# A change to a kernel

A Trainium2 kernel in raw Bass. Each change is traced through the code before it is run; then its result is given, and at the end why.

## The inputs

From the reference program:

~~~python
D_MODEL = 1024
BATCH = 1
SEQ = 512
DEPTH = 2
CTX_LEN = 256
GRID_W = 64
HEAD_DIM = 64
N_HEADS_A = (D_MODEL // 2) // HEAD_DIM
N_KV_A = N_HEADS_A // 4
GQA_GROUP = N_HEADS_A // N_KV_A
WINDOW = 128
BLOCK = 128
BAND = BLOCK + 2 * WINDOW
CONV_CH = D_MODEL // 4
CONV_W = 3
DIFF_DIM = 32
N_HEADS_C = (D_MODEL // 4) // (2 * DIFF_DIM)
N_EXPERTS = 16
EXPERT_FF = D_MODEL
CAPACITY_FACTOR = 2
ROPE_THETA = 10000.0
EPS = 1e-6
NEG_INF = -1e30
A_Q = N_HEADS_A * HEAD_DIM
A_KV = N_KV_A * HEAD_DIM
C_QK = N_HEADS_C * 2 * DIFF_DIM
C_V = N_HEADS_C * 2 * DIFF_DIM
PROJ_SPLITS = (A_Q, A_KV, A_KV, CONV_CH, CONV_CH, CONV_CH, C_QK, C_QK, C_V)
PROJ_DIM = A_Q + 2 * A_KV + 3 * CONV_CH + 2 * C_QK + C_V
MIX_DIM = A_Q + CONV_CH + C_V
kernel_name = 'hybrid_parallel_heads_ec_moe_dit'
_drawn_inputs = setup_inputs
def setup_inputs(seed: int = 0) -> dict:
    key = jax.random.key(seed)
    ks = jax.random.split(key, 20)
    D = D_MODEL
    f32 = jnp.float32
    def nrm(k, shape, s):
        return jax.random.normal(k, shape, f32) * s
    return {
        'x': nrm(ks[0], (BATCH, SEQ, D), 1.0),
        'c': nrm(ks[1], (BATCH, D), 1.0),
        'ctx': nrm(ks[2], (BATCH, CTX_LEN, D), 1.0),
        'c_ctx': nrm(ks[3], (D,), 1.0),
        'w_ada': nrm(ks[4], (DEPTH, D, 6 * D), 0.5 * D ** -0.5),
        'b_ada': nrm(ks[5], (DEPTH, 6 * D), 0.02),
        'norm1': 1.0 + nrm(ks[6], (DEPTH, D), 0.02),
        'norm2': 1.0 + nrm(ks[7], (DEPTH, D), 0.02),
        'w_in': nrm(ks[8], (DEPTH, D, PROJ_DIM), D ** -0.5),
        'w_out': nrm(ks[9], (DEPTH, MIX_DIM, D), MIX_DIM ** -0.5),
        'attn_sink': nrm(ks[10], (DEPTH, N_HEADS_A), 0.5),
        'conv_w': nrm(ks[11], (DEPTH, CONV_W, CONV_CH), CONV_W ** -0.5),
        'diff_lambda': nrm(ks[12], (DEPTH, 4, DIFF_DIM), 0.1),
        'diff_subln': 1.0 + nrm(ks[13], (DEPTH, 2 * DIFF_DIM), 0.02),
        'router': nrm(ks[14], (DEPTH, D, N_EXPERTS), D ** -0.5),
        'w_gate': nrm(ks[15], (DEPTH, N_EXPERTS, D, EXPERT_FF), D ** -0.5),
        'w_up': nrm(ks[16], (DEPTH, N_EXPERTS, D, EXPERT_FF), D ** -0.5),
        'w_down': nrm(ks[17], (DEPTH, N_EXPERTS, EXPERT_FF, D), EXPERT_FF ** -0.5),
        'norm_final': 1.0 + nrm(ks[18], (D,), 0.02),
    }
def setup_inputs(seed=0):
    import zlib
    import numpy as np
    out = dict(_drawn_inputs(seed))
    spreads = {}
    factors = {'norm1': 5.367,
     'norm2': 6.235,
     'attn_sink': 8.0,
     'diff_subln': 190.915,
     'norm_final': 23.819,
     'diff_lambda': 2.739}
    for name, (base, spread) in spreads.items():
        noise = np.random.default_rng([zlib.crc32(name.encode()), seed]).standard_normal(out[name].shape)
        drawn = base * np.exp(spread * noise) if base else spread * noise
        out[name] = __import__('jax').numpy.asarray(drawn.astype(out[name].dtype))
    for name, factor in factors.items():
        out[name] = (out[name] * factor).astype(out[name].dtype)
    return out
~~~

## The kernel

This version passes the check below. Parts that the changes do not touch are left out, as marked.

~~~python
import math
from contextlib import ExitStack
import numpy as np
import concourse.bass as bass
from concourse import mybir
F32 = mybir.dt.float32
F32R = mybir.dt.float32r
BF16 = mybir.dt.bfloat16
U32 = mybir.dt.uint32
ALU = mybir.AluOpType
ACT = mybir.ActivationFunctionType
AX_X = mybir.AxisListType.X
AX_XY = mybir.AxisListType.XY
P = 128
# ... lines 15 to 20 left out
HEAD = 64
DIFF = 32
CAPACITY_FACTOR = 2
# ... lines 24 to 33 left out
        for axis in ((pos // GRID_W).astype(np.float32), (pos % GRID_W).astype(np.float32)):
# ... lines 35 to 52 left out
def build_program(nc, x, ctx, w_ada, w_adat, w_ahead, c_rows, w_in, w_out, router, w_gate, w_up, w_down, norm_final, small_in, rope, numbers, out):
    DEPTH, D = w_adat.shape[0], x.shape[2]
# ... lines 55 to 57 left out
    SEQ, CTX = x.shape[1], ctx.shape[1]
    NX, NC = SEQ // P, CTX // P
    NB = NX + NC
    T = NB * P
    KD = D // P
    NE = router.shape[3]
    F = w_gate.shape[5]
    KF = F // P
    CAPX, CAPC = CAPACITY_FACTOR * SEQ // NE, CAPACITY_FACTOR * CTX // NE
# ... lines 67 to 76 left out
    def sb(name, shape, dt=F32):
        return es.enter_context(nc.sbuf_tensor(name, shape, dt))
    def sem(name):
        return es.enter_context(nc.semaphore(name))
# ... lines 81 to 86 left out
    BIG = 7680
# ... lines 88 to 115 left out
    PADX, PADC = SEQ + 2, CTX + 2
# ... lines 117 to 125 left out
    o_h = [area(BIG + 5120 + D * n, 8, P) for n in range(2)]
# ... lines 127 to 148 left out
    hTs = [area(BIG + 5120 + 16 * CAP, 6, P), area(MOE1 + 16 * CAPX, 4, P)]
    LATE = [SLOT * n for n in range(6)]
    EXTRA = [LATE, [BIG + 11536 + SLOT * n for n in range(4)] + LATE[0:4] + [BIG + 9488]]
    EARLY = [0, 4]
    assert DEPTH == 2
    ident = sb("ident", [P, P])
# ... lines 155 to 157 left out
    LISTS = 80
    sel = sb("sel", [P, NE])
# ... lines 160 to 165 left out
    sink_rest = arena[:, LAMBDAS:LAMBDAS + 16]
    sink_piece = arena[:, LAMBDAS + 16:LAMBDAS + 24].bitcast(BF16)
    cs = sb("cs", [P, KD, 32])
    modrow = sb("modrow", [P, 512])
    lgpart = [modrow[:, P * n:P * n + P] for n in range(2)]
# ... lines 171 to 176 stand in the diff
    nlam = sb("nlam", [P, DEPTH])
    sublc = sb("sublc", [P, DEPTH])
    stat = sb("stat", [P, 3, NB])
    smx = sb("smx", [P, 3, 8])
    rout = sb("rout", [P, DEPTH, KD, 2 * NE])
    aff = sb("aff", [P, NB, NE])
    affm = sb("affm", [P, 2, NB])
    afft = sb("afft", [P, 2, 96])
    vals = sb("vals", [LISTS, CAPX])
    idx = sb("idx", [LISTS, CAPX], U32)
    vpad = sb("vpad", [LISTS, P])
    ipad = sb("ipad", [LISTS, P])
    high = sb("high", [P, 2 * NE])
# ... lines 190 to 192 left out
    spread = sb("spread", [P, 4])
    gT = sb("gT", [P, 2, NE])
# ... lines 195 to 202 left out
    psum = es.enter_context(nc.psum_tensor("psum", [P, 4096], F32))
    def bank(b, n=512, off=0):
        return psum[:, b * 512 + off:b * 512 + off + n]
# ... lines 206 to 254 left out
    def long_place(l, m):
# ... lines 256 to 261 left out
        at = EXTRA[l][x]
# ... lines 263 to 281 left out
        before = sum(len(range(u % LONG_SLOTS, LONG_UNITS, LONG_SLOTS)) for j in range(l))
# ... lines 283 to 293 left out
    s_rout = sem("router_loaded")
# ... lines 295 to 303 left out
    s_norm = [sem("norm_scales1"), sem("norm_scales2")]
# ... lines 305 to 318 left out
    def dlink(e, ins):
        chains["d"] += 1
        ins.then_inc(dch, 1)
        e.wait_ge(dch, chains["d"])
# ... lines 323 to 330 left out
    def nq(l):
        return NB if l < DEPTH - 1 else NX
# ... lines 333 to 358 left out
    def scored(st, x):
        s0 = scores_at(st, x)
        if st.kind == "W":
            return psum[:, s0:s0 + st.width]
        return psum[:, s0:s0 + 1024].rearrange("p (h k) -> p h k", h=2)[:, :, 0:half_keys(st)]
# ... lines 364 to 370 left out
    SQUARES_AT, SQUARE_CHUNKS = 1, 4
    def square_columns(l, c):
        n = nq(l) * P // 2
        return c % 2, slice(c // 2 * n, c // 2 * n + n), n
# ... lines 375 to 380 stand in the diff
        for j in range(6):
            cuts = (0, 3, 6, 8) if l == DEPTH - 1 and j < 4 else (0, 4, 8)
            plan += [(j, "main", range(a, b)) for a, b in zip(cuts, cuts[1:])]
        if l < DEPTH - 1:
# ... lines 385 to 389 left out
    def ends(ks):
        return len(ks) > 0 and ks[-1] == KD - 1
    def conv_results(l, i):
        return sum(ends(ks) for _, _, ks in conv_plan(l)[:max(i, 0)])
    def reader_before(l, i):
        mine = set(ATT[l][i].pt)
        return max([st.pair + 1 for st in ATT[l][:i] if mine & set(st.pt)], default=0)
    def list_groups(l):
# ... lines 398 to 403 stand in the diff
        s |= dict.fromkeys("pa pb".split(), NB - 1)
        s |= dict.fromkeys("rope ropeb".split(), NX)
        s |= dict.fromkeys("qe qde x1 ort orc oxn ot od oa lp lc lg".split(), n)
        s |= dict.fromkeys("S nm exp".split(), 16 * n)
# ... lines 408 to 413 left out
        s |= dict.fromkeys("asub aexp aff aT pad rows ri".split(), len(list_groups(l)))
# ... lines 415 to 417 left out
        both = l < DEPTH - 1
# ... lines 419 to 445 left out
    def stream(b):
        return 0 if b < NX else 1
    def lam_init(l):
        return 0.8 - 0.6 * math.exp(-0.3 * l)
    def row_x(l, t):
        return held[t] if l == DEPTH - 1 else o_x[t % 3]
    def row_n(l, t):
        return h_n[t % 2] if l == DEPTH - 1 else o_n[t % 2]
# ... lines 454 to 496 left out
    def _(sp):
# ... lines 498 to 508 left out
        for l in range(DEPTH):
            base = where[("exp", l)]
            while n < base:
# ... lines 512 to 518 left out
                if n == where[("winD", l)]:
                    sp.wait_ge(free, spent(where[("winC", l, 0)] + LONG_SLOTS) - RING + 1)
                    if l == 0:
                        sp.dma_start(long_slot(l, LONG_SLOTS),
                                     c_rows.rearrange("(a s) k -> a s k", a=1).broadcast_to([P, 2, D])).then_inc(s_crow, 16)
                    else:
                        sp.wait_ge(s_crd, 16)
                        sp.dma_start(c_row(l, 0), silu_row[0:1, :].broadcast_to([P, D])).then_inc(s_crow, 16)
# ... lines 527 to 541 left out
            def load_long(which, expert, m0):
                for q in range(4):
# ... lines 544 to 549 left out
                    if m == RING + EARLY[l]:
                        sp.wait_ge(free, spent(where[("wout", l)]) + 4)
                        if l < DEPTH - 1:
                            sp.wait_ge(*LS[l]("gl", 16))
                            sp.wait_ge(*LS[l]("ot", nq(l)))
# ... lines 555 to 570 left out
        sp.dma_start(fgain, norm_final.rearrange("(a n) -> a n", a=1).broadcast_to([P, D])).then_inc(s_nf, 16)
# ... lines 572 to 576 left out
    def _(pool):
# ... lines 578 to 603 left out
        for l in range(DEPTH):
# ... lines 605 to 637 left out
            for t in range(3):
                pool.dma_start(row_x(l, t), rows(t)).then_inc(L[f"ox{t % 3}"], 16)
            if l == DEPTH - 1:
                pool.wait_ge(*L("ox0", 16))
                pool.dma_start(row_x(l, 3), rows(3)).then_inc(L["ox0"], 16)
            else:
                pool.wait_ge(s_crd, 16)
                pool.dma_start(ahead_c, silu_row.rearrange("(a s) k -> a s k", a=1).broadcast_to([P, 2, D])
# ... lines 646 to 648 left out
            for t in range(nq(l)):
                if l < DEPTH - 1:
                    pool.wait_ge(*L("x1", t + 1))
                    pool.dma_start(res[toks(t), :], o_x[t % 3]).then_inc(L[f"stx{t % 3}"], 16)
                pool.wait_ge(*L("oxn", t + 1))
                pool.dma_start(xnd[toks(t), :], row_n(l, t)).then_inc(L[f"stn{t % 2}"], 16)
                if l < DEPTH - 1:
                    for u in (2 * t + 1, 2 * t + 2):
                        if AHEAD_SLOTS <= u < AHEAD_UNITS:
# ... lines 658 to 663 stand in the diff
            for j in range(2):
                pool.wait_ge(*L(f"stn{j}", 16 * len(range(j, NX, 2))))
            n_tok = CAP if l < DEPTH - 1 else CAPX
            if l == DEPTH - 1:
                pool.wait_ge(*L("lg", nq(l)))
                pool.dma_start(modrow[:], numbers.broadcast_to([P, SEQ])).then_inc(s_num, 16)
            pool.wait_ge(*L("ri", 1))
            plink(pool, pool.tensor_copy(gidx[0:CAPX, :], iT[0:CAPX, 0:1]))
            halves_of = res.rearrange("t (h n) -> (t h) n", h=2)
            quarters_of = res.rearrange("t (j n) -> (t j) n", j=4)
            def gather():
                pool.indirect_dma_start(out=xg[l][0:n_tok, :], out_offset=None, in_=xnd,
                                        in_offset=bass.IndirectOffsetOnAxis(ap=gidx[0:n_tok, 0:1], axis=0)
                                        ).then_inc(L["gat"], 16)
            if l < DEPTH - 1:
                pool.indirect_dma_start(out=xg[l][0:CAPX, :], out_offset=None, in_=xnd[0:SEQ, :],
                                        in_offset=bass.IndirectOffsetOnAxis(ap=gidx[0:CAPX, 0:1], axis=0)
# ... lines 681 to 683 left out
                pool.wait_ge(*L("ri", 2))
                pool.indirect_dma_start(out=xg[l][CAPX:CAP, :], out_offset=None, in_=xnd,
                                        in_offset=bass.IndirectOffsetOnAxis(ap=cidx[:, 0:1], axis=0)
# ... lines 687 to 717 left out
            pool.dma_start(ahead_no, numbers[:, 0:AHEAD * P].broadcast_to([P, AHEAD * P])).then_inc(s_ahead_no, 16)
# ... lines 719 to 754 left out
    def _(act):
        act.dma_start(lamr, small_in[:, SMALL:SMALL + LAMBDAS]).then_inc(s_lamr, 16)
        act.wait_ge(s_const, 1)
        act.dma_start(rout[:, :, :, 0:NE], router).then_inc(s_rout, 16)
# ... lines 759 to 764 left out
        for l in range(DEPTH):
# ... lines 766 to 775 left out
            for i in range(NB + 2):
                if i < NB:
                    t, s = i, stream(i)
                    act.wait_ge(s_norm[0], l + 1)
                    act.wait_ge(*L("nt", t + 1))
                    for k in range(4, 8):
                        ins = act.activation(hT[:, k, toks(t)], bank(1, P, (k - 4) * P), ACT.Identity,
                                             bias=mod[:, l, k, s:s + 1], scale=acol[:, l, 0, k, s:s + 1])
# ... lines 784 to 789 left out
                if 1 <= i <= NB:
# ... lines 791 to 805 left out
                    act.activation(v_sb[:, t, :], bank(kb, P, P), ACT.Copy).then_inc(L["kvc"], 1)
                if i >= 2:
                    t = i - 2
                    if t < nq(l):
                        act.wait_ge(*L("ta", t + 1))
                        act.activation(qT[:, :, toks(t)], bank(6).rearrange("p (a m) -> p a m", a=4), ACT.Copy,
                                       scale=HEAD ** -0.5).then_inc(L["qe"], 1)
# ... lines 813 to 834 left out
            def exponent(st, x):
# ... lines 836 to 842 left out
                act.activation(p, scored(st, x), ACT.Exp,
                               bias=smx[:, 0, u % 8:u % 8 + 1], accum_out=smx[:, 1, u % 8:u % 8 + 1]
                               ).then_inc(L["exp"], 1)
            for i in range(len(steps) + 2):
                j, part, ks = conv_piece(l, i - 1)
                if ends(ks) and j < 2:
                    act.wait_ge(*conv_done(l, j, part))
                    at, n = (1, SEQ) if part == "main" else (PADX + 1, CTX)
                    act.activation(upad[:, j, at:at + n], bank(6, n), ACT.Copy).then_inc(L["ce"], 1)
# ... lines 852 to 854 left out
                if i >= 2:
# ... lines 856 to 859 left out
                    for x, buf in enumerate(st.pt):
                        at, n = turned_at(st, x), len(st.blocks)
                        ins = act.activation(PT[buf][:, 0:n, :],
                                             psum[:, at:at + n * P].rearrange("p (a m) -> p a m", a=n), ACT.Copy)
                    ins.then_inc(L["c4"], 1)
            act.wait_ge(*L("dss", SQUARE_CHUNKS))
            for c in range(SQUARE_CHUNKS):
                cc, cols, _ = square_columns(l, c)
                act.activation(sqd[:, cc, cols], sqd[:, cc, cols], ACT.Sqrt, bias=eps[:]).then_inc(L["drt"], 1)
            act.wait_ge(s_norm[1], l + 1)
            for t in range(nq(l)):
                s = stream(t)
                if t == NX:
                    act.wait_ge(*L("asub", 1))
                    act.activation(aff[:, 0:NX, :], aff[:, 0:NX, :], ACT.Exp).then_inc(L["aexp"], 1)
                    act.activation(rootx[:], eps[:], ACT.Sqrt)
                act.wait_ge(*L("x1", t + 1))
                if t >= 2:
                    act.wait_ge(*L("ot", t - 1))
                    act.wait_ge(*L(f"stn{t % 2}", 16 * (t // 2)))
# ... lines 880 to 896 stand in the diff
                act.activation(lgpart[t % 2], bank(7, P, P * (t % 2)), ACT.Copy).then_inc(L["lc"], 1)
            b0, b1 = list_groups(l)[-1][0:2]
            act.wait_ge(*L("asub", len(list_groups(l))))
            act.activation(aff[:, b0:b1, :], aff[:, b0:b1, :], ACT.Exp).then_inc(L["aexp"], 1)
# ... lines 901 to 905 left out
            act.activation(g2row[l][:, 0:n_col], psum[:, 0:n_col], ACT.Copy).then_inc(L["g2e"], 1)
# ... lines 907 to 909 left out
            def silu(e, units_done):
                act.wait_ge(free, units_done)
                act.activation(sg[l][:, 0:n_col], psum[:, 1024:1024 + n_col], ACT.Silu).then_inc(L["silu"], 1)
# ... lines 913 to 923 left out
    def _(pe):
        mm, tr = pe.matmul, pe.transpose
        pe.wait_ge(s_const, 1)
        pe.wait_ge(s_cs, 1)
        def ada_mm(gi, at=0):
# ... lines 929 to 955 left out
        for l in range(DEPTH):
            L = LS[l]
            last = l == DEPTH - 1
            for i in range(NB + 2):
# ... lines 960 to 989 left out
                if i >= 2:
# ... lines 991 to 1006 left out
                    tr(bank(kbank, P, P), rk[t % 2][:, P:2 * P], ident[:]).then_inc(L["ta"], 1)
# ... lines 1008 to 1100 left out
            def turn(st):
# ... lines 1102 to 1106 left out
                for x in range(len(st.pt)):
                    at = turned_at(st, x)
                    for m in range(len(st.blocks)):
                        ins = tr(psum[:, at + m * P:at + (m + 1) * P], prob[(2 * st.i + x) % NPROB][:, m * P:(m + 1) * P],
                                 ident[:])
                ins.then_inc(L["T"], 1)
            def values(st):
                pe.wait_ge(*L("c4", st.i + 1))
                if st.pair:
                    pe.wait_ge(*L("mix", st.pair))
                a0 = values_at(st)
                if square_chunk(l, st):
                    cc, cols, n = square_chunk(l, st)
                    pe.wait_ge(*L("dsq", (st.i - 4 * nq(l) - SQUARES_AT) // 2 + 1))
# ... lines 1121 to 1126 stand in the diff
                        if st.kind == "D":
                            v = vd_sb[:, kb, (st.n - 1 + x) * 64:(st.n + x) * 64]
                        else:
                            v = v_sb[:, kb, (st.n // 2) * 64:(st.n // 2) * 64 + 64]
                        ins = mm(psum[64 * x:64 * x + 64, a0:a0 + P], v, PT[bufs[x]][:, n, :], start=n == 0,
                                 stop=n == len(st.blocks) - 1)
                ins.then_inc(L["AV"], 1)
            def first_gates(r, ks):
                if ks[0] == 0:
                    pe.wait_ge(s_mod, l + 1)
                for k in ks:
                    ins = mm(bank(gates_at(r), P, k * P), mod[:, l, 16 + k, r:r + 1].broadcast_to([P, P]), ident[:],
                             start=True, stop=True)
                if ks[-1] == KD - 1:
# ... lines 1141 to 1164 left out
            def second_gates():
                pe.wait_ge(*L("x1", nq(l) - 1))
                for k in range(KD):
                    r0, c0 = 64 * (k // 4), (k % 4) * P
                    ins = mm(psum[r0:r0 + CAPX, c0:c0 + P], mod[:, l, 40 + k, 0:1].broadcast_to([P, CAPX]),
                             ident[:], start=True, stop=True)
                if not last:
                    for k in range(KD):
                        r0, c0 = 32 * (k // 2), 512 + (k % 2) * P
                        ins = mm(psum[r0:r0 + CAPC, c0:c0 + P], mod[:, l, 40 + k, 1:2].broadcast_to([P, CAPC]),
                                 ident[:], start=True, stop=True)
                ins.then_inc(L["gx"], 1)
            wo = where[("wout", l)]
            if l == 0:
                pe.wait_ge(s_rout, 16)
            def mixed_rows(t, ks):
                for k in ks:
                    if t == 0 and k % 2 == 0:
                        arrive(pe, wo + k // 2)
                    if k == 6 and t in (0, nq(l) // 2):
                        pe.wait_ge(*L("dnorm", 2 if t == 0 else SQUARE_CHUNKS))
                    for n in range(2):
                        ins = mm(bank(2 * (t % 2) + n), mixc(k)[:, toks(t)], slot(wo + k // 2, 2)[:, k % 2, n * 512:(n + 1) * 512],
                                 start=k == 0, stop=k == KD - 1)
                    if t == nq(l) - 1 and k % 2 == 1:
                        ins.then_inc(free, 1)
# ... lines 1191 to 1210 stand in the diff
                        ins = mm(psum[32 * j:32 * j + 32, 3584 + P * (t % 2):3584 + P * (t % 2) + P],
                                 rout[:, l, 4 * r + j, :], o_h[t % 2][:, 4 * r + j, :], start=r == 0, stop=r == 1)
                ins.then_inc(L["lp"], 1)
            def logits(t):
# ... lines 1215 to 1221 stand in the diff
                for b in range(2):
                    ins = tr(psum[0:rows, LISTS_AT + b * P:LISTS_AT + (b + 1) * P], afft[:, b, 0:rows], ident[:])
                ins.then_inc(L["aT"], 1)
# ... lines 1225 to 1233 stand in the diff
                    if i == 1:
# ... lines 1235 to 1260 stand in the diff
            else:
                turn_lists(1)
            pe.wait_ge(*L("ri", 1))
            pe.wait_ge(*L("g2e", 1))
            def turn_rows(e):
                pe.wait_ge(*L("gat", e * 16 + 16))
                rows, step = (CAPX, CAPX) if last else (CAP, P)
                for k in range(KD):
                    ins = tr(bank(0, rows, k * step), xg[l][0:rows, k * P:(k + 1) * P], ident[0:rows, 0:rows])
                ins.then_inc(L["xt"], 1)
            def product(e, m0, b, lhs, lhs_c, between=None):
                for q in range(4):
# ... lines 1273 to 1276 left out
                    for kk in range(2):
                        k = 2 * q + kk
                        w = weights[:, kk * D:(kk + 1) * D]
                        if last:
                            for n in range(2):
                                ins = mm(psum[64 * n:64 * n + 64, b * 512:(b + 1) * 512], lhs(k),
                                         w[:, n * 512:(n + 1) * 512], start=k == 0, stop=k == KD - 1)
                        else:
                            for n in range(2):
                                for g in range(2):
                                    r0 = 64 * n + 32 * g
# ... lines 1288 to 1308 left out
            def part_of(e, m0, b, lhs, latents, before=None):
                for q in range(4):
# ... lines 1311 to 1314 left out
                    for kk in range(2):
                        k = 2 * q + kk
                        w = weights[:, kk * D:(kk + 1) * D]
                        for j in range(4):
                            r0, n, g = 32 * j, j // 2, j % 2
# ... lines 1320 to 1333 left out
            if last:
                mm(bank(0, NE), ident[:], sel[:], start=True, stop=True).then_inc(L["sa"], 1)
# ... lines 1336 to 1338 left out
            else:
# ... lines 1340 to 1343 left out
                pe.wait_ge(*L("x1", nq(l)))
# ... lines 1345 to 1348 left out
                pe.wait_ge(*L("ri", 2))
# ... lines 1350 to 1429 left out
    def _(dve):
        tt, ts, stt = dve.tensor_tensor, dve.tensor_scalar, dve.scalar_tensor_tensor
# ... lines 1432 to 1444 left out
        for row in (0, 32, 64):
# ... lines 1446 to 1454 left out
        dve.tensor_reduce(lam2[:].rearrange("p l j -> p (l j)"), lamp[:].rearrange("p l j d -> p (l j) d"),
                          axis=AX_X, op=ALU.add).then_inc(s_lamx, 1)
# ... lines 1457 to 1465 left out
        def ada_col(gi, b=1):
# ... lines 1467 to 1470 left out
            tt(mod[:, l, 4 * g:4 * g + 4, :], modsum[:],
               bcol[:, l, 4 * g:4 * g + 4].unsqueeze(2).broadcast_to([P, 4, 2]), ALU.add).then_inc(s_col, 1)
# ... lines 1473 to 1475 left out
        def norm_scales(l, which, n):
            c0, n0 = (8, 32)[which], 16 + 16 * which + 8 * l
            stt(acol[:, l, which, :, 0:n], mod[:, l, c0:c0 + 8, 0:n], 1.0,
                pack[:, n0:n0 + 8].unsqueeze(2).broadcast_to([P, 8, n]), ALU.add, ALU.mult).then_inc(s_norm[which], 1)
        def long_sums(l, first, count):
            n = long_streams(l)
            for o in range(first, first + count):
# ... lines 1483 to 1491 left out
                stt(products[:, o % 3, :], long_slot(l, u % LONG_SLOTS)[:, j, :], 1.0, c_row(l, s), ALU.mult, ALU.mult,
                    accum_out=mod[:, l, LONG_CHUNK + c, s:s + 1]).then_inc(long_sum, 1)
            if count and first + count == LONG_CHUNKS * n:
                dve.wait_ge(*long_summed(l, LONG_UNITS))
                m = mod[:, l, LONG_CHUNK:, 0:n]
                tt(m, m, bcol[:, l, LONG_CHUNK:].unsqueeze(2).broadcast_to([P, LONG_CHUNKS, n]), ALU.add).then_inc(s_mod, 1)
                dve.wait_ge(s_mod, l + 1)
                norm_scales(l, 1, n)
        def ahead_sums(u):
            if u == 0:
                dve.wait_ge(s_ahead_c, 16)
            dve.wait_ge(ahead_landed[u % AHEAD_SLOTS], 16 * (u // AHEAD_SLOTS + 1))
            for o in range(4 * u, 4 * u + 4):
                c, s = divmod(o, 2)
                if o >= 2:
                    dve.wait_ge(ahead_sum, o - 1)
                stt(ahead_p[u == AHEAD_UNITS - 1][:, o % 2, :], ahead_w[u % AHEAD_SLOTS][:, c % 2, :], 1.0, ahead_c[:, s, :], ALU.mult, ALU.mult,
                    accum_out=mod[:, 1, c, s:s + 1]).then_inc(ahead_sum, 1)
            if u == AHEAD_UNITS - 1:
                dve.wait_ge(ahead_sum, 4 * AHEAD_UNITS)
                m = mod[:, 1, 0:2 * AHEAD_UNITS, :]
                tt(m, m, bcol[:, 1, 0:2 * AHEAD_UNITS].unsqueeze(2).broadcast_to([P, 2 * AHEAD_UNITS, 2]), ALU.add
                   ).then_inc(s_ahead_mod, 1)
                dve.wait_ge(s_ahead_mod, 1)
                norm_scales(1, 0, 2)
        def normed(l, t):
# ... lines 1518 to 1522 left out
            ts(n_n[t % 2], n_x[t % 3], stat[:, 2, t:t + 1], None, ALU.mult).then_inc(L["xn"], 1)
# ... lines 1524 to 1528 left out
        dve.wait_ge(s_norm[0], 1)
# ... lines 1530 to 1539 left out
        for l in range(DEPTH):
# ... lines 1541 to 1583 left out
            for i in range(NB + 1):
                long_sums(l, sum(LONG_A[l]) + sum(LONG_D[l][:i]), LONG_D[l][i])
                if i < NX:
# ... lines 1587 to 1594 left out
                    dlink(dve, tt(rq[t % 2].rearrange("p (g d) -> p g d", d=DIFF),
                                  bank(2 + t % 2).rearrange("p (g d) -> p g d", d=DIFF),
                                  C.unsqueeze(1).broadcast_to([P, 16, DIFF]), ALU.mult))
                    tt(rq[t % 2], rq[t % 2], rtmp, ALU.add).then_inc(L["ropeb"], 1)
                if i >= 1:
                    t = i - 1
                    dve.wait_ge(*L("tb", t + 1))
                    h, at = key_place(t)
                    heads = kd[HEAD * h:HEAD * h + HEAD, :, at:at + P].rearrange("p (a x) m -> p x a m", x=2)
                    for x in range(2):
                        ins = dve.tensor_copy(heads[:, x], psum[HEAD * x:HEAD * x + HEAD, 3584:3840]
# ... lines 1606 to 1609 left out
            steps = ATT[l]
            def maximum(st, x):
                u = 2 * st.i + x
                dve.wait_ge(*L("S", u + 1))
                dve.tensor_reduce(smx[:, 0, u % 8:u % 8 + 1], scored(st, x), axis=AX_X if st.kind == "W" else AX_XY, op=ALU.max,
# ... lines 1615 to 1623 stand in the diff
                dve.tensor_copy((dout[:, st.n // 2, :] if st.kind == "D" else mixc(st.n))[:, toks(st.b)],
                                psum[:, a0:a0 + P]).then_inc(L["mix"], 1)
            def strips(part):
                return [(0, 0, SEQ)] * (part == "main") + [(SEQ, PADX, CTX)] * (part == "ctx")
            def convolved(j, part):
                tile, cc = j // 2, j % 2
                dve.wait_ge(*conv_done(l, j, part))
                for c0, p0, n in strips(part):
                    if tile == 1:
                        r = upad[:, cc, p0 + 1:p0 + 1 + n]
                        ins = tt(r, r, bank(6, n), ALU.mult)
                    else:
                        r = convo[:, cc, c0:c0 + n]
                        ins = tt(r, r, bank(6, n), ALU.mult)
                ins.then_inc(L["ce"], 1)
            def taps(j, part, i):
# ... lines 1640 to 1642 left out
                for c0, p0, n in strips(part):
                    r = convo[:, cc, c0:c0 + n]
                    dlink(dve, ts(r, upad[:, cc, p0:p0 + n], w[0], None, ALU.mult))
                    dlink(dve, stt(r, upad[:, cc, p0 + 1:p0 + 1 + n], w[1], r, ALU.mult, ALU.add))
                    dlink(dve, stt(r, upad[:, cc, p0 + 2:p0 + 2 + n], w[2], r, ALU.mult, ALU.add))
            for i in range(len(steps) + 4):
# ... lines 1649 to 1653 left out
                if 1 <= i <= len(steps):
# ... lines 1655 to 1660 left out
                    if st.kind == "D":
                        r = smx[:, 2, u + 1:u + 2]
                        tt(r, r, nlam[:, l:l + 1], ALU.mult).then_inc(L["rl"], 1)
                    else:
                        ts(p0, p0, smx[:, 2, u:u + 1], None, ALU.mult)
                        ts(p1, p1, smx[:, 2, u + 1:u + 2], None, ALU.mult).then_inc(L["scaled"], 1)
# ... lines 1667 to 1669 left out
                if 1 <= i <= len(steps) and steps[i - 1].kind == "D":
                    st = steps[i - 1]
                    u = 2 * st.i % 8
                    p0, p1 = weights(st)
                    dve.wait_ge(*L("rl", st.i + 1))
                    dve.wait_ge(*L("first", st.i + 1))
                    stt(p0, p1, smx[:, 2, u + 1:u + 2], p0, ALU.mult, ALU.add).then_inc(L["scaled"], 1)
                if i >= 3 and i - 3 < len(steps) and steps[i - 3].closes and steps[i - 3].kind == "D":
# ... lines 1678 to 1683 stand in the diff
                cc, cols, _ = square_columns(l, c)
                dve.wait_ge(*L("drt", c + 1))
                dlink(dve, dve.reciprocal(sqd[:, cc, cols], sqd[:, cc, cols]))
                stt(hT[:, 6 + cc, cols], dout[:, cc, cols], sublc[:, l:l + 1], sqd[:, cc, cols], ALU.mult, ALU.mult
                    ).then_inc(L["dnorm"], 1)
            if not last:
                dve.wait_ge(*L("dnorm", SQUARE_CHUNKS))
                dve.tensor_copy(g1row[1], bank(gates_at(1), D)).then_inc(L["gxe"], 1)
            def per_block(col, b0, b1):
                return affm[:, col, b0:b1].unsqueeze(2).broadcast_to([P, b1 - b0, NE])
            def shifted(g):
# ... lines 1695 to 1702 stand in the diff
                dlink(dve, dve.tensor_reduce(affm[:, 0, b0:b1], aff[:, b0:b1, :], axis=AX_X, op=ALU.add))
                dlink(dve, dve.reciprocal(affm[:, 1, b0:b1], affm[:, 0, b0:b1]))
                for b in range(b0, b1, 2):
                    ins = tt(afft[:, :, 16 * b:16 * b + NE], aff[:, b:b + 2, :],
                             affm[:, 1, b:b + 2].unsqueeze(2).broadcast_to([P, 2, NE]), ALU.mult)
                ins.then_inc(L["aff"], 1)
# ... lines 1709 to 1711 left out
            def lists_in(g):
                rows = list_rows(g)
                dve.wait_ge(*L("aT", g + 1))
                ins = dve.tensor_copy(work[l][rows, 0:2 * P], psum[rows, LISTS_AT:LISTS_AT + 2 * P])
                if g == 0:
                    ins.then_inc(L["li"], 1)
                    dve.wait_ge(*L("li", 1))
                else:
                    dlink(dve, ins)
            def best_eight(g, r):
                rows = list_rows(g)
                wk = work[l][rows, 0:2 * P]
                v8, i8 = vals[rows, 8 * r:8 * r + 8], idx[rows, 8 * r:8 * r + 8]
                dlink(dve, dve.max(v8, wk))
                dlink(dve, dve.max_index(i8, v8, wk))
                if 8 * r + 8 < list_groups(l)[g][3]:
                    dlink(dve, dve.match_replace(wk, v8, wk, -1.0))
            def copies(ap, n):
                return ap.unsqueeze(1).broadcast_to([NE, P // n, n])
            def slots_out(g):
                for pad, lists in ((vpad, vals), (ipad, idx)):
                    if g == 0:
                        dve.tensor_copy(pad[0:NE, :].rearrange("p (h c) -> p h c", h=2), copies(lists[0:NE, :], CAPX))
                        ins = ts(pad[32:48, :].rearrange("p (h c) -> p h c", h=2), copies(lists[32:48, ::-1], CAPX),
                                 float(2 * P) if pad is ipad else 0.0, None, ALU.add)
                    else:
# ... lines 1738 to 1754 stand in the diff
                dve.wait_ge(*L("rows", 2))
                ts(cidx[:], ctx_i[0:CAPC, 0:1], float(SEQ), None, ALU.add)
                ts(iT[CAPX:CAP, :], ctx_i[CAPX:CAP, :], float(SEQ), None, ALU.add).then_inc(L["ri"], 1)
                dve.tensor_copy(gT[:, 1, :], ctx_v)
                ts(jT[:, 1, :], ctx_i, spread[:, 2:3], spread[:, 3:4], ALU.mult, ALU.add)
                dve.wait_ge(*L("ri", 2))
            n_col = 512 if last else 768
            dve.wait_ge(*L("gxe", 1 if last else 2))
# ... lines 1763 to 1805 stand in the diff
                lists_in(0)
# ... lines 1807 to 1813 stand in the diff
            parts = [(0, 0, CAPX)] if last else [(0, 0, CAPX), (1, CAPX, CAP)]
            turned = psum[:, 0:512 if last else 1024].rearrange("p (k m) -> p k m", k=8)
            def rows_in(e, par):
                dve.wait_ge(*L("xt", e + 1))
                for s, a, b in parts:
                    ins = tt(xs[l][par][:, :, a:b], turned[:, :, a:b],
                             acol[:, l, 1, :, s:s + 1].broadcast_to([P, 8, b - a]), ALU.mult)
                ins.then_inc(L["xm"], 1)
                dve.wait_ge(*L("xm", e + 1))
                for s, a, b in parts:
                    ins = tt(xs[l][par][:, :, a:b], xs[l][par][:, :, a:b],
                             mod[:, l, 24:32, s:s + 1].broadcast_to([P, 8, b - a]), ALU.add)
                ins.then_inc(L["xs"], 1)
            def gated(e, units_done):
# ... lines 1828 to 1831 left out
                tt(hrow[l][:, 0:n_col], psum[:, 2048:2048 + n_col], sg[l][:, 0:n_col], ALU.mult).then_inc(L["he"], 1)
            def hidden_out(e, to=hTs[l]):
                dve.wait_ge(*L("th", e + 1))
                dve.tensor_copy(to[:, 0:n_col // P, :], psum[:, 0:n_col].rearrange("p (f m) -> p f m", m=P)
                                ).then_inc(L["hs"], 1)
            def rows_out(e, units_done):
# ... lines 1838 to 1844 left out
                dve.tensor_copy(gcur[:, 0:n_set], gT[:, 0:n_set, e] if isinstance(e, int)
                                else gT[:, 0:n_set, bass.ds(e, 1)]).then_inc(L["gc"], 1)
# ... lines 1847 to 1868 left out
            def first_latents():
# ... lines 1870 to 1872 left out
                tt(c0, c0, mod[:, l, 24:32, 0:1].broadcast_to([P, 8, CAPX]), ALU.add).then_inc(L["xsl"], 1)
            def first_context():
# ... lines 1875 to 1879 left out
                tt(c1, c1, mod[:, l, 24:32, 1:2].broadcast_to([P, 8, CAPC]), ALU.add).then_inc(L["xs"], 1)
# ... lines 1881 to 1911 left out
            else:
# ... lines 1913 to 1915 left out
                tt(hrow[l][:, 0:512], psum[:, 2048:2560], sg[l][:, 0:512], ALU.mult).then_inc(L["xsl"], 1)
                dve.wait_ge(free, unit_no(l, e, UP + 4))
                tt(hrow[l][:, 512:768], psum[:, 2560:2816], sg[l][:, 512:768], ALU.mult).then_inc(L["he"], 1)
                dve.wait_ge(*L("xtl", 3))
                dve.tensor_copy(hTs[l][:, 0:4, :], psum[:, 0:512].rearrange("p (f m) -> p f m", m=P)).then_inc(L["xsl"], 1)
# ... lines 1921 to 1930 left out
            dve.tensor_copy(gcur[:, 0:n_set], gT[:, 0:n_set, e]).then_inc(L["gc"], 1)
            dve.wait_ge(*L("gc", e + 1))
            dve.wait_ge(last_lat, 1)
            stt(yg[l][:, 0:512], bank(6), gcur[:, 0:1], g2row[l][:, 0:512], ALU.mult, ALU.mult).then_inc(lat_yg, 1)
            for t in range(AHEAD):
                dve.wait_ge(ahead_mm, t + 1)
                dve.wait_ge(*rows_landed(l + 1, t))
                tt(n_x[t], n_x[t], bank(2 + 2 * t, D), ALU.add).then_inc(ahead_x, 1)
# ... lines 1939 to 1951 left out
        for t in range(NX):
# ... lines 1953 to 1957 left out
            stt(held[t], held[t], stat[:, 2, t:t + 1], fgain, ALU.mult, ALU.mult).then_inc(f_out, 1)
# ... lines 1959 to 1991 left out
~~~

## The check

Each version is built for the chip and then run in the instruction-level simulator with its race detector on. The run must end, and the outputs must be finite and agree with the reference within bounds. A version can fail by a data race, a semaphore race, a deadlock, NaN or inf, wrong values, a read of memory that it has not written, or a refusal by the build. The simulator fills memory that was never written with NaN and refuses most reads of bytes that still belong to an earlier tile.

## Change 1, to the kernel above

~~~diff
--- before.py
+++ after.py
@@ -171,6 +171,10 @@
     modsum = sb("modsum", [P, 4, 2])
     mod = sb("mod", [P, DEPTH, 48, 2])
     acol = sb("acol", [P, DEPTH, 2, KD, 2])
+    base_row = cs[:, 0, :].rearrange("p (s e) -> p s e", s=2)
+    sel_ctx = cs[:, 1, 0:NE]
+    shift_prod = cs[:, 2:6, :].rearrange("p a b -> p (a b)").rearrange("p (k e) -> p k e", k=KD)
+    shift_part = cs[:, 6, :]
     lamr = arena[:, 0:LAMBDAS]
     lamp = sb("lamp", [P, DEPTH, 2, DIFF])
     lam2 = sb("lam2", [P, DEPTH, 2])
@@ -375,6 +379,9 @@
     def square_chunk(l, st):
         c = st.i - 4 * nq(l) - SQUARES_AT
         return square_columns(l, c) if st.kind == "W" and 0 <= c < SQUARE_CHUNKS else None
+    SHIFT_MADE, SHIFT_SPREAD = 2, 3
+    def shift_columns(l):
+        return NE if l == DEPTH - 1 else 2 * NE
     ATT = [attention(l) for l in range(DEPTH)]
     def conv_plan(l):
         plan = []
@@ -398,6 +405,12 @@
         latents = (0, NX, (0, 32), CAPX)
         return [latents, (NX, NB, (64,), CAPC)] if l < DEPTH - 1 else [latents]
     LISTS_AT = 3840
+    def across_at(l, r0):
+        if r0 == 64:
+            return 5 * 512
+        if l == DEPTH - 1:
+            return (3 - r0 // 32) * 512
+        return (7 - r0 // 32) * 512 + 256
     def signals(l):
         n = nq(l)
         s = dict.fromkeys("xn rt nt hd ha kvc ta ke vdc tb kde".split(), NB)
@@ -658,6 +671,7 @@
                             load_ahead(u)
                 if l < DEPTH - 1 and t + 3 < nq(l):
                     pool.wait_ge(*L(f"stx{t % 3}", 16 * (t // 3 + 1)))
+                    pool.wait_ge(*L("ot", t + 1))
                     pool.dma_start(o_x[t % 3], rows(t + 3)).then_inc(L[f"ox{t % 3}"], 16)
             for j in range(3 if l < DEPTH - 1 else 0):
                 pool.wait_ge(*L(f"stx{j}", 16 * len(range(j, nq(l), 3))))
@@ -880,17 +894,14 @@
                 alink(act, act.activation(row_n(l, t), row_x(l, t), ACT.Square, accum_out=stat[:, 0, t:t + 1]))
                 act.activation(stat[:, 1, t:t + 1], stat[:, 0, t:t + 1], ACT.Sqrt, bias=eps[:], scale=1.0 / D
                                ).then_inc(L["ort"], 1)
+                act.wait_ge(*L("ot", t + 1))
+                if t >= 2:
+                    act.wait_ge(*L("lg", t - 1))
+                act.activation(o_h[t % 2][:, 4:8, :], bank(5).rearrange("p (k m) -> p k m", m=P), ACT.Copy).then_inc(L["oa"], 1)
                 act.wait_ge(*L("orc", t + 1))
                 act.activation(row_n(l, t), row_x(l, t), ACT.Copy, scale=stat[:, 2, t:t + 1]).then_inc(L["oxn"], 1)
                 if t == nq(l) - 1:
                     act.activation(rootx[:], eps[:], ACT.Exp)
-                act.wait_ge(*L("ot", t + 1))
-                if t >= 2:
-                    act.wait_ge(*L("lg", t - 1))
-                for k in range(4, 8):
-                    ins = act.activation(o_h[t % 2][:, k, :], bank(5, P, (k - 4) * P), ACT.Identity,
-                                         bias=mod[:, l, 24 + k, s:s + 1], scale=acol[:, l, 1, k, s:s + 1])
-                ins.then_inc(L["oa"], 1)
                 act.wait_ge(*L("lp", t + 1))
                 if t >= 2:
                     act.wait_ge(*L("lg", t - 1))
@@ -1121,6 +1132,10 @@
                     for h in range(2):
                         mm(psum[64 * h:64 * h + 64, a0 + P:a0 + P + n], halves[:, h:h + 1].broadcast_to([P, HEAD]),
                            sqd[:, cc, cols], start=True, stop=True)
+                if st.i == SHIFT_SPREAD:
+                    n = shift_columns(l)
+                    mm(psum[:, a0 + 256:a0 + 256 + n], spread[:, 0:1].broadcast_to([P, P]), shift_part[:, 0:n], start=True,
+                       stop=True)
                 bufs = st.pt if st.kind == "W" else steps[st.i - 1].pt + st.pt
                 for n, kb in enumerate(st.blocks):
                     for x in range(2):
@@ -1191,20 +1206,22 @@
                 if t < nq(l) - 1 and ks[-1] == KD - 1:
                     ins.then_inc(L["po"], 1)
             def turned_rows(t):
-                pe.wait_ge(*L("oxn", t + 1))
+                pe.wait_ge(*L("x1", t + 1))
                 if t == 0:
                     pe.wait_ge(*L("gxe", 1 if last else 2))
                 else:
                     pe.wait_ge(*L("od", t))
                     pe.wait_ge(*L("oa", t))
                 for k in range(KD):
-                    ins = tr(bank(4, P, k * P), row_n(l, t)[:, k * P:(k + 1) * P], ident[:])
+                    ins = tr(bank(4, P, k * P), row_x(l, t)[:, k * P:(k + 1) * P], ident[:])
                 ins.then_inc(L["ot"], 1)
             def logit_parts(t):
                 if t == 0:
                     pe.wait_ge(*L("gxe", 1 if last else 2))
                 if t == NX:
                     pe.wait_ge(*L("li", 1))
+                if t == NX + 1:
+                    pe.wait_ge(*L("ri", 1))
                 for r in range(2):
                     pe.wait_ge(*L("oa" if r else "od", t + 1))
                     for j in range(4):
@@ -1215,7 +1232,7 @@
                 pe.wait_ge(*L("lc", t + 1))
                 if t == NX:
                     pe.wait_ge(*L("asub", 1))
-                mm(bank(6, NE, t * NE), lgpart[t % 2], sel[:], start=True, stop=True).then_inc(L["lg"], 1)
+                mm(bank(6, NE, t * NE), lgpart[t % 2], sel[:] if t < NX else sel_ctx, start=True, stop=True).then_inc(L["lg"], 1)
             def turn_lists(g):
                 rows = list_groups(l)[g][2][-1] + NE
                 pe.wait_ge(*L("aff", g + 1))
@@ -1225,9 +1242,9 @@
             def slots_across(g):
                 pe.wait_ge(*L("pad", g + 1))
                 for r0 in list_groups(l)[g][2]:
-                    b, off = (5, 0) if r0 == 64 else (3 - r0 // 32, 0)
-                    mm(bank(b, NE, off), vpad[r0:r0 + NE, :], sel[r0:r0 + NE, :], start=True, stop=True)
-                    ins = mm(bank(b, NE, off + NE), ipad[r0:r0 + NE, :], sel[r0:r0 + NE, :], start=True, stop=True)
+                    at = across_at(l, r0)
+                    mm(psum[:, at:at + NE], vpad[r0:r0 + NE, :], sel[r0:r0 + NE, :], start=True, stop=True)
+                    ins = mm(psum[:, at + NE:at + 2 * NE], ipad[r0:r0 + NE, :], sel[r0:r0 + NE, :], start=True, stop=True)
                 ins.then_inc(L["rows"], 1)
             for i in range(nq(l) + 1):
                 if i < nq(l):
@@ -1235,26 +1252,25 @@
                         pe.wait_ge(*L("gxe", 1))
                     if i >= 2:
                         pe.wait_ge(*L("x1", i - 1))
-                    if i == NX + 1:
-                        mixed_rows(i, range(0, 3))
-                        turn_lists(0)
-                        mixed_rows(i, range(3, 4))
-                    else:
-                        mixed_rows(i, range(0, 4))
+                    mixed_rows(i, range(0, 2))
                 else:
                     second_gates()
+                if i == NX + 2:
+                    slots_across(0)
                 if i >= 1:
                     turned_rows(i - 1)
-                if i == NX + 2:
-                    slots_across(0)
+                if i == NX + 1:
+                    turn_lists(0)
+                if i < nq(l):
+                    mixed_rows(i, range(2, 4))
+                if i >= 1:
+                    logit_parts(i - 1)
                 if i < nq(l):
                     mixed_rows(i, range(4, 6))
                 if i >= 1:
-                    logit_parts(i - 1)
+                    logits(i - 1)
                 if i < nq(l):
                     mixed_rows(i, range(6, 8))
-                if i >= 1:
-                    logits(i - 1)
             if last:
                 turn_lists(0)
                 slots_across(0)
@@ -1615,9 +1631,24 @@
                                   negate=True).then_inc(L["nm"], 1)
             def weights(st):
                 return [prob[(2 * st.i + x) % NPROB][:, 0:st.keys] for x in range(2)]
+            def router_made():
+                dve.wait_ge(s_rout, 16)
+                dve.wait_ge(s_norm[1], l + 1)
+                plain = rout[:, l, :, 0:NE]
+                for s in range(1 if last else 2):
+                    dlink(dve, tt(shift_prod, plain, mod[:, l, 24:32, s:s + 1].broadcast_to([P, KD, NE]), ALU.mult))
+                    dlink(dve, dve.tensor_reduce(shift_part[:, NE * s:NE * s + NE], shift_prod.rearrange("p k e -> p e k"),
+                                                 axis=AX_X, op=ALU.add))
+                if not last:
+                    dve.tensor_reduce(sel_ctx, ident[:].rearrange("p (j e) -> p e j", j=4)[:, NE:2 * NE, :], axis=AX_X, op=ALU.add)
+                    dlink(dve, tt(rout[:, l, :, NE:2 * NE], plain, acol[:, l, 1, :, 1:2].broadcast_to([P, KD, NE]), ALU.mult))
+                dlink(dve, tt(plain, plain, acol[:, l, 1, :, 0:1].broadcast_to([P, KD, NE]), ALU.mult))
             def mixed(st):
                 dve.wait_ge(*L("AV", st.pair + 1))
                 a0 = values_at(st)
+                if st.i == SHIFT_SPREAD:
+                    n = shift_columns(l)
+                    ts(cs[:, 0, 0:n], psum[:, a0 + 256:a0 + 256 + n], 0.5, None, ALU.mult)
                 if square_chunk(l, st):
                     cc, cols, n = square_chunk(l, st)
                     dve.tensor_copy(sqd[:, cc, cols], psum[:, a0 + P:a0 + P + n]).then_inc(L["dss"], 1)
@@ -1678,6 +1709,8 @@
                     mixed(steps[i - 3])
                 if ends(ks) and j // 2 == 1:
                     taps(j, part, i - 1)
+                if i == SHIFT_MADE:
+                    router_made()
             dve.wait_ge(*L("gx", 1 if last else 2))
             dve.tensor_copy(g1row[0], bank(gates_at(0), D)).then_inc(L["gxe"], 1)
             for c in range(SQUARE_CHUNKS):
@@ -1695,8 +1728,11 @@
                 b0, b1 = list_groups(l)[g][0:2]
                 lgt = bank(6, (b1 - b0) * NE, b0 * NE).rearrange("p (b e) -> p b e", e=NE)
                 dve.wait_ge(*L("lg", b1))
-                dlink(dve, dve.tensor_reduce(affm[:, 0, b0:b1], lgt, axis=AX_X, op=ALU.max))
-                tt(aff[:, b0:b1, :], lgt, per_block(0, b0, b1), ALU.subtract).then_inc(L["asub"], 1)
+                for t in range(b0, b1):
+                    ins = stt(aff[:, t, :], lgt[:, t - b0, :], stat[:, 2, t:t + 1], base_row[:, stream(t), :], ALU.mult, ALU.add)
+                dlink(dve, ins)
+                dlink(dve, dve.tensor_reduce(affm[:, 0, b0:b1], aff[:, b0:b1, :], axis=AX_X, op=ALU.max))
+                tt(aff[:, b0:b1, :], aff[:, b0:b1, :], per_block(0, b0, b1), ALU.subtract).then_inc(L["asub"], 1)
             def affinities(g):
                 b0, b1 = list_groups(l)[g][0:2]
                 dve.wait_ge(*L("aexp", g + 1))
@@ -1738,17 +1774,17 @@
                         ins = dve.tensor_copy(pad[64:80, :].rearrange("p (h c) -> p h c", h=4),
                                               copies(lists[64:80, 0:CAPC], CAPC))
                 ins.then_inc(L["pad"], 1)
-            low_v, low_i = [bank(3, NE, n * NE) for n in (0, 1)]
+            low_v, low_i = [psum[:, across_at(l, 0) + n * NE:across_at(l, 0) + n * NE + NE] for n in (0, 1)]
             ctx_v, ctx_i = [bank(5, NE, n * NE) for n in (0, 1)]
             def latents_merged():
                 dve.wait_ge(*L("rows", 1))
-                dlink(dve, dve.tensor_copy(high[:], bank(2, 2 * NE)))
+                dlink(dve, dve.tensor_copy(high[:], psum[:, across_at(l, 32):across_at(l, 32) + 2 * NE]))
                 tt(first[:], low_v, high[:, 0:NE], ALU.is_ge)
                 dlink(dve, tt(apart[:], low_i, high[:, NE:2 * NE], ALU.subtract))
                 dlink(dve, tt(apart[:], apart[:], first[:], ALU.mult))
+                tt(gT[:, 0, :], low_v, high[:, 0:NE], ALU.max)
                 dlink(dve, tt(token[:], high[:, NE:2 * NE], apart[:], ALU.add))
                 dve.tensor_copy(iT[0:CAPX, :], token[0:CAPX, :]).then_inc(L["ri"], 1)
-                tt(gT[:, 0, :], low_v, high[:, 0:NE], ALU.max)
                 ts(jT[:, 0, :], token[:], spread[:, 0:1], spread[:, 1:2], ALU.mult, ALU.add)
                 dve.wait_ge(*L("ri", 1))
             def context_placed():
@@ -1763,43 +1799,35 @@
             dve.wait_ge(*L("dnorm", SQUARE_CHUNKS))
             for t in range(nq(l)):
                 s = stream(t)
+                if t == NX:
+                    shifted(0)
                 dve.wait_ge(*done_o(l, t))
                 dve.wait_ge(*L(f"ox{t % 3}", 16 * (t // 3 + 1)))
                 if last and t >= 2:
                     dve.wait_ge(*L("ot", t - 1))
                     dve.wait_ge(*L(f"stn{t % 2}", 16 * (t // 2)))
-                if t == NX:
-                    shifted(0)
                 part = row_n(l, t) if last else o_t
                 dlink(dve, tt(part, bank(2 * (t % 2), D), g1row[s], ALU.mult))
+                if t == NX + 1:
+                    latents_merged()
                 tt(row_x(l, t), row_x(l, t), part, ALU.add).then_inc(L["x1"], 1)
                 if t == NX:
                     affinities(0)
-                if t == NX + 1:
-                    best_eight(0, 5)
                 dve.wait_ge(*L("ort", t + 1))
                 dve.reciprocal(stat[:, 2, t:t + 1], stat[:, 1, t:t + 1]).then_inc(L["orc"], 1)
-                if not last and 1 <= t < NX:
-                    ahead_sums(2 * t - 1)
-                if t == NX:
-                    lists_in(0)
-                    best_eight(0, 0)
-                if t == NX + 1:
-                    best_eight(0, 6)
-                    best_eight(0, 7)
-                    slots_out(0)
                 dve.wait_ge(*L("ot", t + 1))
                 if t >= 2:
                     dve.wait_ge(*L("lg", t - 1))
-                for k in range(4):
-                    ins = ts(o_h[t % 2][:, k, :], bank(4, P, k * P), acol[:, l, 1, k, s:s + 1],
-                             mod[:, l, 24 + k, s:s + 1], ALU.mult, ALU.add)
-                ins.then_inc(L["od"], 1)
+                dve.tensor_copy(o_h[t % 2][:, 0:4, :], bank(4).rearrange("p (k m) -> p k m", m=P)).then_inc(L["od"], 1)
                 if not last and t < NX:
+                    if t >= 1:
+                        ahead_sums(2 * t - 1)
                     ahead_sums(2 * t)
                 if t == NX:
-                    for r in range(1, 5):
+                    lists_in(0)
+                    for r in range(CAPX // 8):
                         best_eight(0, r)
+                    slots_out(0)
             if last:
                 shifted(0)
                 affinities(0)
@@ -1807,7 +1835,7 @@
                 for r in range(CAPX // 8):
                     best_eight(0, r)
                 slots_out(0)
-            latents_merged()
+                latents_merged()
             n_set = 2
             if last:
                 dve.tensor_copy(gT[:, 1, :], token[:])
~~~

### Trace

1. The hunks in order.
- Names: `base_row`, `sel_ctx`, `shift_prod` and `shift_part` become views of `cs` rows 0, 1, 2 to 5 and 6.
- `SHIFT_MADE`, `SHIFT_SPREAD`, `shift_columns` are new.
- `across_at` moves layer 0's slot lists to columns 3840 (bank 7) and 3328 (bank 6).
- Pool waits `ot` before reloading `o_x`.
- ACT moves its `o_h` half ahead of `orc`/`oxn` and makes it a plain Copy of bank 5.
- PE: a partition-sum matmul at `a0 + 256`; `turned_rows` reads `row_x` after `x1`; `logit_parts` waits `ri` at t=5; `logits` picks `sel_ctx`; `slots_across` and the i loop are reordered.
- DVE: `router_made`, a read in `mixed`, `shifted` applies stat and base, `gT` moves before `ri`, and the t loop is reordered with `latents_merged` inside t=5.

2. Is the algebra the same? Formerly logit = sum((x·r·a + shift)·W). Now `plain` becomes W·a, `stt(... stat[:, 2, t:t + 1], base_row[:, stream(t), :], ALU.mult, ALU.add)` gives r·sum(x·a·W) + base, with base = sum(shift·W). `shift_prod` [P,8,16] reduced over k gives the per-partition part. The matmul multiplies by `spread[:, 0:1]`, and DVE by 0.5. The use `token*spread0+spread1` with rows `(t h)`, h=2, needs spread0 = 2, so the product is 1. The line that fills `spread` is left out.

3. Context columns: M is 32 per quadrant j, so psum row 32j+e is an expert with latent scale for e<16 and context scale for e>=16. `ident` viewed `p e j`, rows 16:32, summed over j is 1 where p%32 = 16+e. That is the selector wanted. The upper half is made from `plain` before `plain` is scaled, and `dlink` separates them. For the last layer the upper columns keep their earlier content and `sel` is used, as before.

4. Is `cs` free at i=2? PE's `ada_mm` reads it; its filling and calls are left out. DVE waits `s_norm[1] >= l+1`, which follows `s_mod`, for which layer 0's mod must be complete. Layer 1 uses row products (`ahead_sums`, `long_sums`) in the printed lines. Could that wait block DVE on itself? `long_sums` is printed in the i loop before attention, which ends before `router_made`; the schedule constants and lines 1649-1653 are left out, so this stays a residual risk.

5. Who orders `shift_part` for PE? `values(3)` waits `c4 >= 4`, needing T 4, which needs `scaled` of step 3, issued at DVE i=4, after `router_made` at i=2. Does step 3 close? A D step pairs `steps[st.i - 1]` with heads `st.n - 1 + x`, so odd steps close. `mixed` for it runs at i=6 after `AV >= 2`. Columns a0+256..a0+288 lie in the span a0+128..a0+512 used by the 384-wide squares, so one bank. The start flag there precedes the AV group, so clearing the bits harms nothing. `base_row` is then written by DVE, which alone reads it. `values_at` for D steps is left out.

6. `row_x` as transpose source. Layer 0 reloads `o_x[t%3]` for t+3: pool has waited `oxn`, `stx` and now `ot` t+1, so ACT, the store and PE are all done. In layer 1 `held[t]` is not reloaded within the loop. For row_n, DVE at t=2 waits `stn0 >= 16`, and that store follows oxn 1. Safe.

7. `ot` no longer implies `oxn`. SP reloads after `gl` and `ot nq`. The line that increments `gl` is left out, but the latent gather is issued after pool's loop, which waits `oxn` 6. ACT issues oxn(6) only after waiting `ot` 6. If `gl` marks that gather, it implies both. Conversely `ri` 1 now comes before x1(6): may the gather overwrite rows PE still transposes? Pool's own `oxn` 6 wait implies `ot` 6, which blocks that.

8. Ordinary trips. t=0: x1 1; PE `turned_rows(0)` waits x1 1 and gxe; ACT gives ort 1 before waiting ot 1; DVE gives orc 1, then waits ot 1, copies bank 4, od 1. ACT copies bank 5, oa 1, then orc, oxn. No cycle. t=2: both sides wait lg 1 (`logits(0)` at PE i=1) before rewriting `o_h[0]`. Bank 4 is DVE's and bank 5 ACT's; PE rewrites them after od t and oa t.

9. t=4, layer 0. DVE `shifted(0)` needs lg 4, from `logits(3)` at PE i=4, before any wait on x1 5. asub 1 frees ACT's Exp. DVE then x1 5, `affinities(0)` aff 1, ort/orc, ot 5, od 5, `lists_in(0)` waits aT 1. PE i=5: mixed k 0-1 (x1 4), `turned_rows(4)`, `turn_lists(0)` (aff 1), mixed, `logit_parts(4)` waits li 1. Acyclic. Bank 7: ACT's read for t=3 ended before lg 4, so transposes there meet no reader; logit parts start after DVE's list read. Eight `best_eight` trips give 64 entries, then pad 1.

10. t=5. DVE reads banks 2-3 into `o_t`, then waits rows 1. PE i=6: `second_gates` needs x1 5, `slots_across(0)` needs pad 1, both already due; only afterwards does `turned_rows(5)` wait x1 6. Had `slots_across` stayed behind it, this would hang; the diff put it first. Bank 7 col 3840: ACT's t=4 read is finished because `logits(4)` waited lc 5; lists were copied at li 1. Bank 6 col 3328: `shifted(0)` read it before asub 1, and logits use columns up to 96.

11. Next writers of those banks: `logit_parts(5)` waits ri 1, and `logits(5)` follows it. All reads of `low_v`, including the moved `gT` max, stand before the linked `token`, whose wait precedes the ri copy. So DVE and PE, or ACT, do not meet in bank 6 or 7. `start=True` there opens no second group: `logit_parts` is not interleaved.

12. Row tiles: rows 0 and 32 lists go to separate banks 7 and 6; by the PSUM page of the Trainium skill, different row tiles cannot access the same bank at the same time.

13. `ahead_sums`: units 0, then (1,2),(3,4),(5,6), in the same order; unit 2t is loaded by pool at t-1 after oxn t, which depends on nothing later in DVE. Slot waits are left out, but unit order and trip stay the same. `stat` for t=4,5 is read in `shifted(1)` after lg 6, same engine as its writer. Operands: each `stt` has one PSUM tensor, Copy takes fp32 PSUM to SBUF; legal.

14. Last layer: nq=4, so no i reaches 5; lists go to banks 3 and 2 and `latents_merged` stands under `if last`, after `slots_out(0)`.

15. Weighing: no printed line gives a fault. The riskiest new access is PE's read of `o_x` against the reload and gather, closed by `pool.wait_ge(*L("ot", t + 1))` and the `oxn` 6 wait. Remaining doubt lies in the hidden schedule of `long_sums` and the last reader of `cs`. Forecast: it passes.

Verdict before the run: it passes the check (chance of passing: 80 in 100).

### Result

The version passed the check. It also gave the right result on a Trainium2 chip.

## Why change 1 passed

A near version failed with a data race:

~~~text
PsumBankConflict: PSUM bank conflict (core 0): PE WRITE(psum) and the earlier PE WRITE(psum) both use PSUM bank 7, partitions 0-31, and nothing orders them: the earlier instruction is PE instruction #1630 and engine PE is only synchronized with PE instructions through #1603. PSUM collision: two Tensor Engine matmuls from different row tiles (stationary operands at SBUF partitions 0 and 32, tiling mode 32x128) write the same PSUM bank quadrant (partitions 0-127 and 0-127) without ordering. The PE array runs different row tiles of one tiling mode concurrently; on trn2 this is NRT error 1004 (PSUM_COLLISION) at 4 or more fp32 columns per matmul and silently wrong sums at 1-2 columns.
[cut]
~~~

From that version to this one:

~~~diff
--- before.py
+++ after.py
@@ -409,5 +409,7 @@
         if r0 == 64:
             return 5 * 512
-        return (3 - r0 // 32) * 512 if l == DEPTH - 1 else LISTS_AT + 2 * r0
+        if l == DEPTH - 1:
+            return (3 - r0 // 32) * 512
+        return (7 - r0 // 32) * 512 + 256
     def signals(l):
         n = nq(l)
~~~

The version holds because the two latent slot lists land in different PSUM banks. In `slots_across(0)` the stationary operands are `vpad[r0:r0 + NE, :]` and `ipad[r0:r0 + NE, :]`, starting at partitions 0 and 32. These are two row tiles, and PE queue order does not keep two row tiles apart.

In layer 0, `return (7 - r0 // 32) * 512 + 256` gives column 3840 (bank 7) for r0 = 0 and 3328 (bank 6) for r0 = 32. The near version used `LISTS_AT + 2 * r0`, giving 3840 and 3904, both in bank 7. Its message reports that case: PE writes to bank 7 from stationary partitions 0 and 32, tiling mode 32x128, with nothing ordering them. Disjoint columns do not help. The message states this rule, and the Trainium skill's PSUM page agrees: different row tiles may not write one bank × quadrant at once.

Sharing banks 6 and 7 with other work is also covered: `logit_parts` has `pe.wait_ge(*L("ri", 1))` at t = NX + 1, after `latents_merged` has read both lists. The new t = 5 wait for `rows` is met because `slots_across(0)` stands before `turned_rows(5)`. The check and the chip run both passed. Without either ordering the outcome is not run; a hang is likely in the second case.

The trace in hindsight. Step 12 decided it: lists at rows 0 and 32 go to banks 7 and 6, the very point where the near version failed. Steps 10 and 11 close the new waits and the reuse of those banks. Step 15 ranks the `o_x` reload as riskiest, though the near run points to `across_at`. Step 2 inferred `spread` = 2 from the scatter indices, step 5 lacked `values_at` for D steps, step 7 lacked the increment of `gl`, and steps 4 and 13 lacked the schedule constants and slot waits. The pass settles the values for the tested inputs, and that the program ends; it proves no ordering on the chip beyond the run made.

To carry over. When matmul outputs move to new PSUM columns, compute the bank of each and the start partition of its stationary operand: writes of one tiling mode from different row tiles to the same partition quadrant need different banks, or a wait or an explicit drain between them, even at disjoint columns.
